# A change to a kernel

A Trainium2 kernel in Tile. Each change is traced through the code before it is run; then its result is given, and at the end why.

## The inputs

From the reference program:

~~~python
D_MODEL = 1024
BATCH = 1
SEQ = 512
DEPTH = 1
DEC_BATCH = 8
DEC_SEQ = 4
PAST_LEN = 4096
PAGE_SIZE = 128
BR_WIDTH = D_MODEL
N_BRANCH = 4
SSD_HEAD_DIM = 64
SSD_HEADS = BR_WIDTH // SSD_HEAD_DIM
SSD_GROUPS = 2
SSD_STATE = 128
SSD_CONV = 4
SSD_CONV_DIM = BR_WIDTH + 2 * SSD_GROUPS * SSD_STATE
S5_GROUP = 16
S5_GROUPS = BR_WIDTH // S5_GROUP
S5_STATE = 64
ML_HEADS = 4
ML_HEAD_DIM = BR_WIDTH // ML_HEADS
MEM_TOKENS = 256
XA_HEADS = 4
XA_HEAD_DIM = BR_WIDTH // XA_HEADS
CHUNK = 64
EPS = 1e-6
IN_SIZES = (BR_WIDTH, SSD_CONV_DIM, SSD_HEADS, BR_WIDTH, BR_WIDTH, BR_WIDTH, BR_WIDTH, BR_WIDTH,
            ML_HEADS, ML_HEADS, BR_WIDTH, BR_WIDTH, BR_WIDTH, BR_WIDTH, N_BRANCH * D_MODEL)
D_IN = sum(IN_SIZES)
kernel_name = 'hybrid_ssd_s5_mlstm_memxattn_step'
_first_inputs = setup_inputs
_narrow_inputs = setup_inputs
~~~

The reference program's inputs, by name, type and shape:

~~~text
x_prompt: float32 [1, 512, 1024]
x_sample: float32 [8, 4, 1024]
mem_prompt: float32 [1, 256, 1024]
cache_mem_k: float32 [1, 8, 256, 4, 256]
cache_mem_v: float32 [1, 8, 256, 4, 256]
state_ssd_conv: float32 [1, 8, 3, 1536]
state_ssd: float32 [1, 8, 16, 64, 128]
state_s5_re: float32 [1, 8, 64, 64]
state_s5_im: float32 [1, 8, 64, 64]
state_mlstm_c: float32 [1, 8, 4, 256, 256]
state_mlstm_n: float32 [1, 8, 4, 256]
state_mlstm_m: float32 [1, 8, 4]
norm_in: float32 [1, 1024]
w_in: float32 [1, 1024, 15896]
b_gate: float32 [1, 4096]
b_igate: float32 [1, 4]
b_fgate: float32 [1, 4]
ssd_conv_w: float32 [1, 4, 1536]
ssd_conv_b: float32 [1, 1536]
ssd_dt_bias: float32 [1, 16]
ssd_a_log: float32 [1, 16]
ssd_d: float32 [1, 16]
ssd_norm: float32 [1, 1024]
s5_a_re: float32 [1, 64, 64]
s5_a_im: float32 [1, 64, 64]
s5_log_dt: float32 [1, 64]
s5_b_re: float32 [1, 64, 64, 16]
s5_b_im: float32 [1, 64, 64, 16]
s5_c_re: float32 [1, 64, 16, 64]
s5_c_im: float32 [1, 64, 16, 64]
s5_d: float32 [1, 1024]
s5_glu_w: float32 [1, 1024, 1024]
s5_glu_b: float32 [1, 1024]
ml_norm: float32 [1, 4, 256]
mem_norm: float32 [1, 1024]
w_mem_kv: float32 [1, 1024, 2048]
w_down: float32 [1, 4, 1024, 1024]
w_out: float32 [1, 1024, 1024]
final_norm: float32 [1024]
~~~

## The kernel

This version passes the check below. Parts that the changes do not touch are left out, as marked.

~~~python
from contextlib import ExitStack
import concourse.bass as bass
import concourse.tile as tile
from concourse import mybir
from concourse.masks import make_identity
from concourse._compat import with_exitstack
F32 = mybir.dt.float32
F32R = mybir.dt.float32r
AF = mybir.ActivationFunctionType
ALU = mybir.AluOpType
AX = mybir.AxisListType
PSUM = bass.MemoryType.PSUM
MUL, ADD, SUB, MAX, MIN = ALU.mult, ALU.add, ALU.subtract, ALU.max, ALU.min
P = 128
D = 1024
TP = 512
NB = 8
TS = 32
NT = TP + TS
HALF = NT // 2
NK = D // P
EPS = 1e-6
NEG = -1.0e30
GSQ = (0.7978845608028654 * 0.044715) ** 0.5
C_Z_SSD, C_XBC, C_DT, C_U, C_Z_S5 = 0, 1024, 2560, 2576, 3600
# ... lines 26 to 32 stand in the diff
    cst = ctx.enter_context(tc.tile_pool(name="cst", bufs=1))
    wp = ctx.enter_context(tc.tile_pool(name="wp", bufs=2))
    psg = ctx.enter_context(tc.tile_pool(name="psg", bufs=2, space=PSUM))
    pst = ctx.enter_context(tc.tile_pool(name="pst", bufs=4, space=PSUM))
    def ctile(shape, name, dt=F32):
        return cst.tile(shape, dt, name=name, tag=name)
# ... lines 39 to 45 left out
    def copy(eng, out, in_):
        if eng is S:
            S.copy(out, in_)
        else:
            eng.tensor_copy(out, in_)
    def tt(eng, out, a, b, op):
        eng.tensor_tensor(out, a, b, op)
    def stt(out, a, s, b, op0, op1):
        V.scalar_tensor_tensor(out, a, s, b, op0, op1)
    def cmul(e1, e2, outr, outi, ar, ai, br, bi, t1, t2):
        tt(e1, outr, ar, br, MUL)
        tt(e2, t1, ai, bi, MUL)
        tt(e1, outr, outr, t1, SUB)
        tt(e2, outi, ar, bi, MUL)
        tt(e1, t2, ai, br, MUL)
        tt(e2, outi, outi, t2, ADD)
    st0 = ctx.enter_context(ExitStack())
    x0 = st0.enter_context(tc.tile_pool(name="x0", bufs=2, side="right", reuse_waits="tile"))
    xn = []
    nrow = x0.tile([P, D], F32, name="nrow", tag="nrow", bufs=1)
    for c in range(5):
        xt = x0.tile([P if c < 4 else TS, D], F32, name="xt", tag=f"xt{c}", bufs=1)
# ... lines 68 to 94 left out
    def rsqrt_col(out, ss, scale):
        p, n = ss.shape
        G.tensor_scalar(out, ss, scale, EPS, MUL, ADD)
        tt(G, out, out, nhalf[0:p, :].to_broadcast([p, n]), ALU.pow)
    mneg = ctile([P, P], "mneg")
    G.memset(mneg, 0.0)
    G.affine_select(out=mneg, in_=mneg, pattern=[[1, P]], compare_op=ALU.is_ge, fill=NEG, base=0, channel_multiplier=-1)
    mnegs = ctile([TS, NB, 4], "mnegs")
    G.affine_select(out=mnegs, in_=mneg[0:TS, 0:TS].rearrange("p (b t) -> p b t", t=4), pattern=[[-4, NB], [0, 4]],
                    compare_op=ALU.is_ge, fill=NEG, base=0, channel_multiplier=1)
    mnegs = mnegs.rearrange("p b t -> p (b t)")
    bmask = ctile([P, NB, TS], "bmask")
    G.memset(bmask, 1.0)
    G.affine_select(out=bmask, in_=bmask, pattern=[[-4, NB], [1, TS]], compare_op=ALU.is_ge, fill=0.0, base=0,
                    channel_multiplier=0)
    G.affine_select(out=bmask, in_=bmask, pattern=[[4, NB], [-1, TS]], compare_op=ALU.is_ge, fill=0.0, base=3,
                    channel_multiplier=0)
    brow = ctile([96, NB], "brow")
    G.memset(brow, 1.0)
    G.affine_select(out=brow[0:TS], in_=brow[0:TS], pattern=[[-4, NB]], compare_op=ALU.is_ge, fill=0.0, base=0,
                    channel_multiplier=1)
    G.affine_select(out=brow[0:TS], in_=brow[0:TS], pattern=[[4, NB]], compare_op=ALU.is_ge, fill=0.0, base=3,
                    channel_multiplier=-1)
    V.tensor_copy(brow[32:64], brow[0:32])
    V.tensor_copy(brow[64:96], brow[0:32])
    e2 = ctile([112, 16], "e2", F32R)
    e2f = x0.tile([112, 16], F32, name="e2f", tag="e2f", bufs=1)
    tt(V, e2f, ident[0:112, 0:16], ident[0:112, 32:48], ADD)
    tt(V, e2f, e2f, ident[0:112, 64:80], ADD)
    tt(V, e2, e2f, ident[0:112, 96:112], ADD)
    xh = ctile([P, NK, NT], "xh", F32R)
# ... lines 126 to 132 stand in the diff
    def halves(t):
        return t.rearrange("p (a t) -> p a t", a=2)
    def unit(w, op, perm=False, raw=None, cols=HALF, nh=2, apart=False):
        if raw is None:
            raw = load(w)
        hi = wp.tile([P, NK, P], F32R, name="whi", tag="whi")
        lo = wp.tile([P, NK, P], F32R, name="wlo", tag="wlo")
# ... lines 140 to 144 left out
        S.copy(hv, rv)
        tt(V, lv, rv, hv.bitcast(F32), SUB)
        ps = psg.tile([P, 2, 512], F32, name="pu", tag="pu")
        xhi, xlo = op
        for a_ in (range(nh) if apart else (range(0, nh),)):
            for k in range(NK):
                for wt, xt, first in ((hi, xhi, k == 0), (hi, xlo, False), (lo, xhi, False)):
                    last = k == NK - 1 and wt is lo
# ... lines 153 to 155 left out
    def zgate(pool, c0, tag="zz", bufs=None):
        pu = unit(wcols(c0), x2)
        z = pool.tile([P, NT], F32, name="zz", tag=tag, bufs=bufs)
        S.activation(halves(z), pu[:, :, 0:HALF], AF.Tanh, scale=0.5)
        stt(halves(z), halves(z), 1.0, pu[:, :, 0:HALF], ADD, MUL)
        return z
    def put(hv, lv, v, scale):
        S.activation(hv, v, AF.Copy, scale=scale)
# ... lines 164 to 170 stand in the diff
            if i < NK:
                pg = unit(wcols(C_G + k * D + i * P), x2)
                g = ev.tile([P, NT], F32, name="gt", tag="gt")
                S.activation(halves(g), pg[:, :, 0:HALF], AF.Tanh, scale=0.5, bias=colh("b_gate", k * NK + i))
# ... lines 175 to 178 left out
            if i > NK:
                return
            g = gq[i - 1]
            pd = unit(I["w_down"][0, k][:, (i - 1) * P:i * P], o2)
            if first:
                stt(halves(merged[:, i - 1, :]), halves(g), 1.0, pd[:, :, 0:HALF], ADD, MUL)
            else:
                stt(halves(g), halves(g), 1.0, pd[:, :, 0:HALF], ADD, MUL)
                tt(G, merged[:, i - 1, :], merged[:, i - 1, :], g, ADD)
            yield
    def step(gen, n=1):
        for _ in range(n):
            next(gen, None)
    for c in range(5):
        n = P if c < 4 else TS
        sq = x0.tile([P, D], F32, name="sq", tag="sq")
        ss = x0.tile([P, 1], F32, name="ss", tag="ss")
        S.activation(sq[0:n], xn[c], AF.Square, accum_out=ss[0:n])
        r = x0.tile([P, 1], F32, name="r", tag="r")
        rsqrt_col(r[0:n], ss[0:n], 1.0 / D)
        stt(xn[c], xn[c], r[0:n], nrow[0:n], MUL, MUL)
        if c < 4:
            for hb in range(2):
# ... lines 202 to 204 left out
                ks_, cs_ = slice(4 * hb, 4 * hb + 4), slice(c * P, (c + 1) * P)
# ... lines 206 to 221 left out
    for nm, n in (("b_gate", 32), ("mem_norm", 8), ("ssd_conv_w", 48), ("ssd_conv_b", 12),
                  ("ssd_norm", 8), ("s5_glu_b", 8)):
        src = I[nm][0]
        if nm == "ssd_conv_w":
            src = src.rearrange("j (k p) -> (j k) p", p=P)
        else:
            src = src.rearrange("(k p) -> k p", p=P)
        dma(rowA[r0:r0 + n, :], src)
        offs[nm] = r0
        r0 += n
    colA = ctile([P, 116], "colA")
    colH = ctile([P, 116], "colH")
    pb = bank("pb")
# ... lines 235 to 239 left out
    dma(rowB[0:8, :], I["ml_norm"][0].rearrange("h (k p) -> (h k) p", p=P))
    sdr = ctile([40, 2], "sdr")
    dma(sdr[32:40, :], I["ssd_d"][0].rearrange("(k h) -> k h", h=2))
    V.tensor_copy(rowB[32:40, :].rearrange("p (h q) -> p h q", h=2), bc(sdr[32:40, :], 2, 64))
    colB = ctile([P, 40], "colB")
    pb = bank("pb")
    T.transpose(pb[:, 0:40], rowB, ident[0:40, 0:40])
    V.tensor_copy(colB, pb[:, 0:40])
    def col(nm, i):
        o = offs[nm] + i
        return colA[:, o:o + 1]
    def colh(nm, i):
        o = offs[nm] + i
        return colH[:, o:o + 1]
# ... lines 254 to 266 stand in the diff
    mlo = xm.tile([P, NK, 256], F32R, name="mlo", tag="mlo")
    xm0c = ExitStack()
    xm0 = xm0c.enter_context(tc.tile_pool(name="xm0", bufs=1, side="right", reuse_waits="tile"))
    for c in range(2):
        xt = xm0.tile([P, D], F32, name="mt", tag="mt", bufs=2)
        dma(xt, I["mem_prompt"][0, c * P:(c + 1) * P, :])
        sc = xm0.tile([P, 2], F32, name="msc", tag="msc")
        sq = xm0.tile([P, D], F32, name="msq", tag="msq")
        S.activation(sq, xt, AF.Square, accum_out=sc[:, 0:1])
        rsqrt_col(sc[:, 0:1], sc[:, 0:1], 1.0 / D)
        V.tensor_scalar(xt, xt, sc[:, 0:1], None, MUL)
        g0 = offs["mem_norm"]
        for hb in range(2):
# ... lines 280 to 282 left out
            ks_ = slice(4 * hb, 4 * hb + 4)
            cs_ = slice(c * P, (c + 1) * P)
            f = xm0.tile([P, 4, P], F32, name="mf", tag="mf")
            tt(V, f, pb.rearrange("p (a t) -> p a t", a=4), bc(colA[:, g0 + 4 * hb:g0 + 4 * hb + 4], 2, P), MUL)
            S.copy(mh[:, ks_, cs_], f)
            tt(V, mlo[:, ks_, cs_], f, mh[:, ks_, cs_].bitcast(F32), SUB)
# ... lines 289 to 313 stand in the diff
    mflat = merged.rearrange("p k t -> p (k t)")
    moff = [0]
    def mtemp(n):
        moff[0] += n
        assert moff[0] <= NK * NT
# ... lines 319 to 328 left out
    s5_loads = [(sdg, I["s5_d"][0].rearrange("(g c) -> g c", c=16)), (ldv[:, 0:2], I["s5_log_dt"][0].rearrange("(a b) -> a b", b=2))]
    for i, nm in enumerate(("re", "im")):
        s5_loads.append((arow[:, i, :], I["s5_a_" + nm][0].rearrange("(a b) n -> a (b n)", b=2)))
        s5_loads.append((bri[:, i], I["s5_b_" + nm][0].rearrange("(a b) n c -> (b n) a c", b=2)))
    for i, nm in enumerate(("re", "im")):
        for b in range(4):
            for g2 in range(2):
                s5_loads.append((crs[i][:, b, g2, :], I["s5_c_" + nm][0].rearrange("(b a h) c n -> b h a c n", b=4, h=2)[b, g2]))
        for q in range(2):
            s5_loads.append((hrs[:, i, q, :], I["state_s5_" + nm][0].rearrange("b (a h) n -> (b a) (h n)", h=2)[q * P:(q + 1) * P, :]))
    mu = mem_units()
    xk = xmc.enter_context(tc.tile_pool(name="xk", bufs=2, side="right", reuse_waits="tile"))
    pacc = pst.tile([P, 512], F32, name="pacc3", tag="bk")
    for b in range(NB):
        step(mu, 2)
        qm = xk.tile([P, 8, TS], F32, name="qmx", tag="qmx")
        tt(G, qm, qs, bc(bmask[:, b, :], 1, 8), MUL)
        kb = xk.tile([P, 2, D], F32, name="kb", tag="kb")
        dma(kb, I["cache_mem_k"][0, b].rearrange("(c p) h d -> p c (h d)", p=P))
        for dst, src in s5_loads[4 * b:4 * b + 4]:
            dma(dst, src)
        for h in range(4):
            kt_ = xk.tile([P, 2, 256], F32, name="kbt", tag="kbt")
# ... lines 352 to 356 left out
            copy(S if h % 2 else V, kt_.rearrange("p a m -> p (a m)"), pb)
            for dt in range(2):
                T.matmul(pacc[32 * h:32 * h + 32, 0:256], qm[:, 2 * h + dt, :], kt_[:, dt, :],
                         start=b == 0 and dt == 0, stop=b == 7 and dt == 1, tile_position=(0, 32 * h))
    xmc.close()
    xv = xac.enter_context(tc.tile_pool(name="xv", bufs=2, side="right", reuse_waits="tile"))
    xp = xac.enter_context(tc.tile_pool(name="xh", bufs=1, side="right", reuse_waits="tile"))
    sc = xv.tile([P, 2], F32, name="xss", tag="xss")
    V.tensor_reduce(sc[:, 0:1], pacc[:, 0:256], AX.X, MAX)
    V.tensor_scalar(sc[:, 0:1], sc[:, 0:1], -1.0 / 16.0, None, MUL)
    ps_ = xv.tile([P, 256], F32, name="pss", tag="pss", bufs=1)
    S.activation(ps_, pacc[:, 0:256], AF.Exp, scale=1.0 / 16.0, bias=sc[:, 0:1], accum_out=sc[:, 1:2])
    V.reciprocal(sc[:, 1:2], sc[:, 1:2])
    V.tensor_scalar(ps_, ps_, sc[:, 1:2], None, MUL)
    pb = bank("pps")
    for m in range(2):
        T.transpose(pb[:, m * P:(m + 1) * P], ps_[:, m * P:(m + 1) * P], ident)
    pts = xv.tile([P, 2, P], F32, name="pts", tag="pts", bufs=1)
# ... lines 375 to 390 stand in the diff
                    c = 2 * hb + a
                    S.activation(pr_[:, c, :], pb[:, a * 256:(a + 1) * 256], AF.Exp, scale=1.0 / 16.0,
                                 bias=sc[:, c:c + 1], accum_out=sc[:, 4 + c:5 + c])
# ... lines 394 to 409 stand in the diff
                y = zz[:, 0:TP]
                tt(V, y, y, pb, MUL)
                put(oh[:, 2 * h + dt, 0:TP], ol[:, 2 * h + dt, 0:TP], y, 0.5)
    s5c = ExitStack()
# ... lines 414 to 432 left out
    def s5_setup():
# ... lines 434 to 482 left out
        for m in (1, 2, 4):
            mr, mi = bc(pwr[:, m, :], 1, m), bc(pwi[:, m, :], 1, m)
# ... lines 485 to 513 left out
        tt(V, fi, fi, w3, SUB)
# ... lines 515 to 517 left out
        cmul(V, G, bbr, bbi, bc(fr, 2, 16), bc(fi, 2, 16), bri[:, 0], bri[:, 1], b1, b2)
        yield
        for cr, dst in zip(crs, (ctr, cti)):
# ... lines 521 to 523 left out
            S.copy(dst.rearrange("p (b a) c -> p b a c", b=4), pc.rearrange("p (b a c) -> p b a c", b=4, c=16))
        yield
        for ri in range(2):
            ph = bank("ph")
            for q in range(2):
                T.transpose(ph[:, q * P:(q + 1) * P], hrs[:, ri, q, :], ident)
            S.copy(h0[:, ri].rearrange("p b a -> p (b a)"), ph[:, 0:256])
        yield
        pd = bank("pd")
        T.transpose(pd[0:16, 0:64], sdg, ident[0:64, 0:64])
# ... lines 534 to 556 stand in the diff
            vb = xv.tile([P, D], F32, name="vb", tag="vb")
            dma(vb, I["cache_mem_v"][0, b, m * P:(m + 1) * P].rearrange("p h d -> p (h d)"))
            for h in range(4):
# ... lines 560 to 566 stand in the diff
    for dt in range(2):
        T.transpose(pb[:, dt * P:(dt + 1) * P], os2[:, dt * P:(dt + 1) * P], ident)
    yv = xv.tile([P, 8, TS], F32, name="yvx", tag="yvx", bufs=1)
    for dt in range(2):
        tt(V, yv.rearrange("p (h a) t -> p a h t", a=2)[:, dt], pb[:, dt * P:(dt + 1) * P].rearrange("p (h t) -> p h t", h=4),
           zs.rearrange("p (h a) t -> p a h t", a=2)[:, dt], MUL)
    put(oh[:, :, TP:NT], ol[:, :, TP:NT], yv, 0.5)
# ... lines 574 to 576 left out
    s5r = s5c.enter_context(tc.tile_pool(name="s5r", bufs=1, side="right", reuse_waits="tile"))
    def s5_in(f):
        pu = unit(wcols(C_U + f * P), x2, perm=True)
# ... lines 580 to 582 left out
        S.copy(uf[:, :, 8:42], pu[:, 0, 0:272].rearrange("p (k s) -> p s k", s=8))
        S.copy(uf[:, :, 42:72], pu[:, 1, 0:240].rearrange("p (k s) -> p s k", s=8))
        us = pu[:, 1, 240:272].rearrange("p (b t) -> p t b", t=4)
# ... lines 586 to 592 left out
    def s5_mats(f):
        gs = slice(4 * f, 4 * f + 4)
# ... lines 595 to 600 left out
        cmul(V, G, bm[:, 0], bm[:, 1], e4(pwr, 8), e4(pwi, 8), bbrf, bbif, q1[:, :, 0:8, :], q2[:, :, 0:8, :])
        bt = s5r.tile([P, 2, 4, P], F32, name="bt", tag="bt")
# ... lines 603 to 607 left out
        cm = s5r.tile([P, 8, 9, 16], F32, name="cm", tag="cm", bufs=2)
        cmv = cm.rearrange("p (a b) l c -> p a b l c", b=2)
# ... lines 610 to 614 left out
        for g2 in range(2):
            pr = slice(64 * g2, 64 * g2 + 64)
            tt(V, cmv[0:64, :, g2], q1[pr], q2[pr], SUB)
# ... lines 618 to 621 left out
        for g2 in range(2):
            pr = slice(64 * g2, 64 * g2 + 64)
            stt(cmv[64:128, :, g2], q1[pr], -1.0, q2[pr], MUL, SUB)
        bbs = s5r.tile([P, 4, 2, 16], F32, name="bbs", tag="bbs")
        for ri, src in enumerate((bbr, bbi)):
            for g2 in range(2):
                V.tensor_copy(bbs[64 * ri:64 * ri + 64, :, g2, :], src[64 * g2:64 * g2 + 64, gs])
        pk = bank("pk")
        for g2 in range(2):
            for a in range(4):
                T.matmul(pk[32 * a:32 * a + 16, g2 * P:(g2 + 1) * P], bbs[:, a, g2, :],
                         cm[:, 2 * a + g2, 0:8, :].rearrange("p l c -> p (l c)"), start=True, stop=True,
                         tile_position=(0, 32 * a))
        kt = s5r.tile([16, 8, P], F32, name="kt", tag="kt")
        for a in range(4):
            copy(S if a % 2 else V, kt[:, 2 * a:2 * a + 2, :].rearrange("p g x -> p (g x)"), pk[32 * a:32 * a + 16, 0:256])
        dk = s5r.tile([16, 8, 16], F32, name="dk", tag="bbs")
        tt(G, dk, bc(ident[0:16, 0:16], 1, 8), bc(d16[:, 8 * f:8 * f + 8], 2, 16), MUL)
        tt(G, kt[:, :, 0:16], kt[:, :, 0:16], dk, ADD)
        tp = s5r.tile([P, 8, P], F32, name="tp", tag="tp", bufs=2)
        G.memset(tp, 0.0)
# ... lines 643 to 649 stand in the diff
        for g in range(8):
            pr = slice(64 * (g % 2), 64 * (g % 2) + 64)
            for ri in range(2):
                T.matmul(pv[ri][pr, (g // 2) * 72:(g // 2) * 72 + 72], bt[:, ri, g // 2, pr], U[:, g, 8:80],
# ... lines 654 to 658 left out
        t1 = s5r.tile([P, 4, 64], F32, name="t1", tag="t1")
        t2 = s5r.tile([P, 4, 64], F32, name="t2", tag="t2")
        tt(V, gr, E[:, 0], vr, MUL)
        tt(V, t1, E[:, 1], vi, MUL)
        tt(G, gr, gr, t1, ADD)
        tt(V, gi, E[:, 0], vi, MUL)
        tt(V, t2, E[:, 1], vr, MUL)
        tt(G, gi, gi, t2, SUB)
# ... lines 667 to 673 left out
        t1 = s5r.tile([P, 4, 64], F32, name="t1", tag="t1")
        t2 = s5r.tile([P, 4, 64], F32, name="t2", tag="t2")
        t3 = s5r.tile([P, 4, 64], F32, name="t3", tag="t3")
        t4 = s5r.tile([P, 4, 64], F32, name="t4", tag="t4")
        tt(V, t1, E[:, 0], gr, MUL)
        tt(G, t2, E[:, 1], gi, MUL)
        tt(V, t3, E[:, 0], gi, MUL)
        tt(G, t4, E[:, 1], gr, MUL)
        for g2 in range(2):
            pr = slice(64 * g2, 64 * g2 + 64)
            tt(V, hsv[0:64, :, g2, 9:73], t1[pr], t2[pr], SUB)
            tt(V, hsv[64:128, :, g2, 9:73], t3[pr], t4[pr], ADD)
            for ri in range(2):
                V.tensor_copy(hsv[64 * ri:64 * ri + 64, :, g2, 0:8], h0[pr, ri, :, gs].rearrange("p b a -> p a b"))
        V.tensor_copy(hp[:, 8 * f:8 * f + 8], hs_[:, :, 72])
        p4 = (bc(pwr[:, 4, gs], 1, NB), bc(pwi[:, 4, gs], 1, NB))
        t1 = s5r.tile([P, NB, 4], F32, name="s1", tag="t1")
        t2 = s5r.tile([P, NB, 4], F32, name="s2", tag="t2")
        hnr, hni = hn[:, 0, :, gs], hn[:, 1, :, gs]
        cmul(V, V, hnr, hni, *p4, h0[:, 0, :, gs], h0[:, 1, :, gs], t1, t2)
# ... lines 694 to 696 left out
    def s5_y(f, U, cm, tp, hs_):
        yj = s5r.tile([P, 8, 72], F32, name="yj", tag="uf")
        for hb in range(2):
            py = bank("py")
            for g4 in range(4):
                g = 4 * hb + g4
                o = py[:, g4 * 72:(g4 + 1) * 72]
                T.matmul(o, tp[:, g, :], U[:, g, 0:72], start=True, stop=False)
                T.matmul(o, cm[:, g, 1:9, :].rearrange("p l c -> p (l c)"), hs_[:, g, 0:72], start=False, stop=True)
            S.copy(yj[:, 4 * hb:4 * hb + 4, :].rearrange("p g k -> p (g k)"), py[:, 0:288])
# ... lines 707 to 711 left out
    def s5_out(f, yt):
        pn = [bank("pn0"), bank("pn1")]
        T.matmul(pn[0][:, 0:272], permid, yt[:, :, 8:42].rearrange("p j k -> p k j"), start=True, stop=True)
        T.matmul(pn[1][:, 0:240], permid, yt[:, :, 42:72].rearrange("p j k -> p k j"), start=True, stop=True)
# ... lines 716 to 728 stand in the diff
    step(gd)
    for f in range(8):
        bt, cm, tp, E = mt_
        hs_ = s5_scan(f, us_[f], bt, E)
# ... lines 733 to 736 left out
        yt = s5_y(f, us_[f], cm, tp, hs_)
        if f < 6:
            us_.append(s5_in(f + 2))
        step(gd, (1, 2, 2, 2, 2, 1, 2, 2)[f])
    s5_out(7, yt)
    ph = bank("pho")
    T.transpose(ph[0:64, 0:P], hp, ident)
    ho = [s5r.tile([P, 4, P], F32, name="ho", tag=t) for t in ("sc1", "sc2")]
    S.copy(ho[0][0:64, 2, :], ph[0:64, 0:P])
    for ri in range(2):
        dma(O[6 + ri][0, 0], ho[0][0:64, 2, 64 * ri:64 * ri + 64])
# ... lines 748 to 750 left out
        S.copy(ho[ri][:, 0:2, :].rearrange("p q n -> p (q n)"), pq[:, 0:256])
        dma(O[13 + ri][0].rearrange("b (a h) n -> (b a) (h n)", h=2).rearrange("(q p) n -> p q n", p=P), ho[ri][:, 0:2, :])
    s5c.close()
    step(gd, 16)
    mid = ctx.enter_context(tc.tile_pool(name="mid", bufs=1, side="right", reuse_waits="tile"))
# ... lines 756 to 758 left out
    TMm = mtile([P, 4, P], "TMm")
# ... lines 760 to 762 left out
    def glu(gl):
# ... lines 764 to 766 left out
            yield
        for i in range(NK):
            pg = unit(I["s5_glu_w"][0][:, i * P:(i + 1) * P], o2)
# ... lines 770 to 776 stand in the diff
                yield
    with tc.tile_pool(name="sd", bufs=1, side="right", reuse_waits="tile") as sd:
        def dtile(shape, name, dt=F32):
# ... lines 780 to 787 left out
        step(gg, 2)
        raw = wp.tile([P, NK, P], F32, name="raw", tag="raw", bufs=3)
        G.memset(raw, 0.0)
        for d0, c0, n in ((0, C_DT, 16), (32, C_I, 4), (64, C_F, 4)):
            dma(raw[:, :, d0:d0 + n], I["w_in"][0][:, c0:c0 + n].rearrange("(k p) c -> p k c", p=P))
        pu = unit(None, x2, raw=raw)
        bcol = dtile([96, 4], "bcol")
        G.memset(bcol, 0.0)
        dma(bcol[0:16, 0:1], I["ssd_dt_bias"][0].rearrange("(h o) -> h o", o=1))
        dma(bcol[32:36, 0:1], I["b_igate"][0].rearrange("(h o) -> h o", o=1))
        dma(bcol[64:68, 0:1], I["b_fgate"][0].rearrange("(h o) -> h o", o=1))
        dma(bcol[0:16, 2:3], I["ssd_a_log"][0].rearrange("(h o) -> h o", o=1))
# ... lines 800 to 803 left out
        sqa = dtile([P, NT], "sqa")
        xs = dtile([P, 8, TS], "xs")
        zs = dtile([P, 8, TS], "zs")
# ... lines 807 to 810 left out
        sdpc = ExitStack()
# ... lines 812 to 817 left out
        def rows():
            with tc.tile_pool(name="sx", bufs=1, side="left", reuse_waits="tile") as sx:
# ... lines 820 to 973 left out
        def conv(ct):
            pu = unit(wcols(C_XBC + ct * P), x2)
# ... lines 976 to 998 left out
        for g in range(2):
# ... lines 1000 to 1004 left out
            for c in range(4):
                sl = slice(c * P, (c + 1) * P)
# ... lines 1007 to 1012 left out
        for j in range(8):
# ... lines 1014 to 1018 left out
            zz = zgate(sr, C_Z_SSD + j * P)
# ... lines 1020 to 1029 left out
            for h2 in range(2):
# ... lines 1031 to 1033 left out
                for c in range(4):
                    sl = slice(c * P, (c + 1) * P)
                    stt(M[:, h2, sl], pb[:, sl], TM[:, c, 32 + h:33 + h], mneg, SUB, MIN)
# ... lines 1037 to 1039 left out
            for c in range(4):
                sl = slice(c * P, (c + 1) * P)
                for h2 in range(2):
                    T.matmul(py[64 * h2:64 * h2 + 64, sl], xd[:, c, h2, :], M[:, h2, sl], start=True, stop=True)
            Y = sr.tile([P, TP], F32, name="Y", tag="Y", bufs=1)
            stt(Y, x, colB[:, 32 + j:33 + j], py, MUL, ADD)
# ... lines 1046 to 1057 left out
            S.copy(fo, pf[:, 0:P])
            dma(O[5][0, 0, 2 * j:2 * j + 2].rearrange("h q n -> (h q) n"), fo)
            pi = bank("pin")
            for c in range(1, 4):
                sl = slice(c * P, (c + 1) * P)
                T.matmul(pi[:, sl], SS[:, c - 1, :], BC[:, 2 + g, sl], start=True, stop=True)
            pe = bank("pea")
            T.matmul(pe[:, P:TP], head_pair(sr, j)[64:112], AH[64:112, P:TP], start=True, stop=True)
            ea = sr.tile([P, 3 * P], F32, name="ea", tag="ea", bufs=1)
# ... lines 1067 to 1079 stand in the diff
            pb = bank("pco")
            for a in range(4):
                T.transpose(pb[0:27, a * P:(a + 1) * P], cgat[:, q * 4 + a, :], ident)
            cvo = sr.tile([27, 512], F32, name="cvo", tag="M", bufs=1)
            S.copy(cvo, pb[0:27, :])
            dma(O[4][0, 0][:, q * 512:(q + 1) * 512], cvo[0:3, :])
            dma(O[11][0].rearrange("b j c -> (b j) c")[:, q * 512:(q + 1) * 512], cvo[3:27, :])
# ... lines 1087 to 1092 left out
        qs, ks, vs = (mq.tile([P, 8, TS], F32, name=n, tag=n) for n in ("qs", "ks", "vs"))
        def ml_qkv(h, dst):
            for t, keep, c0, sc in zip(dst, (qs, ks, vs), (C_Q, C_K, C_V), (1.0, 1.0 / 16.0, 1.0)):
                for dt in range(2):
                    pu = unit(wcols(c0 + h * 256 + dt * P), x2)
                    S.mul(halves(t[:, dt]), pu[:, :, 0:HALF], sc)
# ... lines 1099 to 1104 left out
        for g in range(2):
# ... lines 1106 to 1110 left out
            S.copy(bstk[0:TS, g, :], bf)
            tt(V, bstk[TS:2 * TS, g, :], bf, bstk[0:TS, g, :].bitcast(F32), SUB)
            S.copy(bstk[2 * TS:96, g, :], bf)
            V.tensor_copy(cbs[:, g, :], pb[0:TS, P:P + TS])
        Ms = sr.tile([TS, 16, TS], F32, name="Ms", tag="Ms", bufs=1)
        pb = bank("pms")
# ... lines 1117 to 1141 left out
        for b in range(NB):
# ... lines 1143 to 1149 left out
            for hb in range(2):
                so = sr.tile([P, 4, P], F32, name="so", tag="so", bufs=4)
                dma(so, I["state_ssd"][0, b, 8 * hb:8 * hb + 8].rearrange("(j h) q n -> (h q) j n", h=2))
# ... lines 1153 to 1156 left out
                S.copy(sT.rearrange("p a n -> p (a n)"), pb)
# ... lines 1158 to 1168 left out
                dma(O[12][0, b, 8 * hb:8 * hb + 8].rearrange("(j h) q n -> (h q) j n", h=2), so)
        py = bank("pys")
# ... lines 1171 to 1176 left out
                a = 2 * (j % 2)
                T.matmul(o, yis[:, a:a + 2, :].rearrange("p h q -> p (h q)"), ident[0:TS, 0:TS], start=True, stop=False)
                for h2 in range(2):
                    T.matmul(o[64 * h2:64 * h2 + 64], xds[:, 2 * j + h2, :], Ms[:, 2 * j + h2, :], start=False, stop=True)
# ... lines 1181 to 1191 stand in the diff
        gd = gate_down(0)
        step(gd, 2)
        pb = bank("pss")
        for c in range(5):
            n = P if c < 4 else TS
            T.matmul(pb[0:n, c:c + 1], sqa[:, c * P:c * P + n], ones[:, 0:1], start=True, stop=True)
# ... lines 1198 to 1201 left out
        rsqrt_col(rc, rc, 0.25 / D)
        pb = bank("prb")
        for c in range(4):
            T.matmul(pb[:, c * P:(c + 1) * P], rc[:, c:c + 1].to_broadcast([P, P]), ident, start=True, stop=True)
        rsc = sr.tile([P, NT], F32, name="rsc", tag="rsc", bufs=1)
        S.mul(rsc[:, 0:TP], pb, 0.5)
        pb = bank("prb")
# ... lines 1209 to 1216 stand in the diff
    os_, zs2 = (ml.tile([P, 8, TS], F32, name=n, tag=n) for n in ("os", "zs2"))
    nfin = ml.tile([P, 8], F32, name="nfin", tag="nfin")
    CE = 258
    with tc.tile_pool(name="mlr", bufs=1, side="right", reuse_waits="tile") as mr:
        for h in range(4):
            qh, kh, vh = qkv
            if h < 3:
                qkv = [(mq if h % 2 else mr).tile([P, 2, NT], F32, name=n, tag=n) for n in ("qh", "kh", "vh")]
# ... lines 1225 to 1229 left out
            W = mr.tile([P, TP], F32, name="W", tag="W")
            for c in range(4):
                sl = slice(c * P, (c + 1) * P)
                stt(W[:, sl], pa[:, sl], TMm[:, c, h:h + 1], mneg, ADD, MIN)
            S.activation(W, W, AF.Exp)
            pq = bank("pqk")
            for c in range(4):
                sl = slice(c * P, (c + 1) * P)
# ... lines 1238 to 1243 stand in the diff
                sl = slice(c * P, (c + 1) * P)
                pb = bank("pkv")
# ... lines 1246 to 1260 stand in the diff
                    p2 = bank("pn2")
                    for dt in range(2):
                        T.matmul(p2[:, 0:257], qh[:, dt, sl], cc[:, dt, 0:257], start=dt == 0, stop=dt == 1)
                    stt(nv, p2[:, 0:257], TMm[:, c, 32 + h:33 + h], nv, MUL, ADD)
# ... lines 1265 to 1271 stand in the diff
                        V.tensor_copy(cn[:, dt, 0:257], p3[:, 0:257])
                cc = cn
            dma(O[8][0, 0, h].rearrange("(a p) e -> p a e", p=P), cc[:, :, 0:256])
            V.tensor_copy(nfin[:, 2 * h:2 * h + 2], cc[:, :, 256])
            step(qg, 6)
            den = mr.tile([P, 4], F32, name="den", tag="den")
            stt(den, num[:, :, 256], -1.0, num[:, :, 256], MUL, MAX)
            tt(V, den, den, TMm[:, :, 96 + h], MAX)
# ... lines 1280 to 1282 left out
            to = mr.tile([P, 2, NT], F32, name="to", tag="to")
            sq = mr.tile([P, TP], F32, name="sqm", tag="sqm")
            for dt in range(2):
                pu = unit(wcols(C_O + h * 256 + dt * P), x2)
                S.activation(halves(to[:, dt]), pu[:, :, 0:HALF], AF.Tanh, scale=0.5)
# ... lines 1288 to 1292 left out
                stt(y, y, 1.0, pb, ADD, MUL)
                if dt == 0:
                    S.activation(sq, y, AF.Square)
                else:
                    s2 = mr.tile([P, TP], F32, name="sq2", tag="W")
                    S.activation(s2, y, AF.Square)
# ... lines 1299 to 1302 left out
            rc = mr.tile([P, 4], F32, name="rcm", tag="rcm")
            V.tensor_copy(rc, pb[:, 0:4])
            rsqrt_col(rc, rc, 0.25 / 256.0)
            pr = bank("prb")
            for c in range(4):
                T.matmul(pr[:, c * P:(c + 1) * P], rc[:, c:c + 1].to_broadcast([P, P]), ident, start=True, stop=True)
            for dt in range(2):
                zz = zgate(mr, C_Z_ML + h * 256 + dt * P)
# ... lines 1311 to 1317 stand in the diff
        k3 = stile([96, D], "k3", F32R)
        v3 = stile([96, 4, CE], "v3", F32R)
        vf = stile([TS, 4, CE], "vf")
        kf = ms.tile([TS, 4, 256], F32, name="kf", tag="km")
        G.memset(vf[:, :, 256:258], 1.0)
        for hb in range(2):
# ... lines 1324 to 1328 left out
            hs = slice(2 * hb, 2 * hb + 2)
# ... lines 1330 to 1333 left out
        S.copy(k3[0:TS], kff)
        S.copy(k3[TS:2 * TS], kff)
        tt(V, k3[2 * TS:96], kff, k3[0:TS].bitcast(F32), SUB)
        S.copy(v3[0:TS], vf)
        S.copy(v3[2 * TS:96], vf)
        tt(V, v3[TS:2 * TS], vf, v3[0:TS].bitcast(F32), SUB)
        pb = bank("pqs")
        for h in range(4):
            for dt in range(2):
                T.matmul(pb[0:TS, h * TS:(h + 1) * TS], ks[:, 2 * h + dt, :], qs[:, 2 * h + dt, :], start=dt == 0, stop=dt == 1)
# ... lines 1344 to 1351 left out
        p1 = bank("pi1")
# ... lines 1353 to 1358 left out
        pb = bank("pnr")
# ... lines 1360 to 1364 left out
        for b in range(NB):
# ... lines 1366 to 1369 left out
            for hb in range(2):
# ... lines 1371 to 1378 left out
                for a in range(4):
                    h = 2 * hb + a // 2
                    pb = bank("pcn")
                    T.matmul(pb[:, 0:CE], km[:, (4 * hb + a) * P:(4 * hb + a + 1) * P], v3[:, h, :], start=True, stop=True)
                    stt(cb[:, a, 0:257], cb[:, a, 0:257], dcm[:, 16 + 4 * b + h:17 + 4 * b + h], pb[:, 0:257], MUL, ADD)
                V.tensor_copy(nnew[:, b, 4 * hb:4 * hb + 4], cb[:, :, 256])
                dma(O[15][0, b, 2 * hb:2 * hb + 2].rearrange("h (a p) e -> p (h a) e", p=P), cb[:, :, 0:256])
        pb = bank("pnn")
# ... lines 1387 to 1391 left out
        dma(O[16][0].rearrange("b h (a p) -> (b h a) p", p=P), nr[:, 0, :])
        dma(O[9][0, 0].rearrange("h (a p) -> (h a) p", p=P), nr[0:8, 1, :])
        stt(nm[:, 0:257], pacc[:, 0:257], smc[:, 1:2], nm[:, 0:257], MUL, ADD)
        sc = stile([P, 4], "sc")
        stt(sc[:, 0:1], nm[:, 256:257], -1.0, nm[:, 256:257], MUL, MAX)
        tt(V, sc[:, 0:1], sc[:, 0:1], smc[:, 3:4], MAX)
        V.reciprocal(sc[:, 0:1], sc[:, 0:1])
# ... lines 1399 to 1404 left out
        V.tensor_scalar(hv, hv, sc[:, 0:1], None, MUL)
        hf = stile([P, 256], "hf")
        stt(hf, po[:, 0:256], 1.0, hv, ADD, MUL)
        S.activation(hv, hf, AF.Square, accum_out=sc[:, 1:2])
        rsqrt_col(sc[:, 1:2], sc[:, 1:2], 0.25 / 256.0)
        V.tensor_scalar(hf, hf, sc[:, 1:2], None, MUL)
        ph = bank("phs")
# ... lines 1412 to 1420 stand in the diff
    mlp.__exit__(None, None, None)
    mqp.__exit__(None, None, None)
    take(stag, 0.25)
    for _ in gd:
        pass
    take(merged, 0.5)
    with tc.tile_pool(name="fo", bufs=1, side="right", reuse_waits="tile") as fo:
        fg = fo.tile([P, D], F32, name="fg", tag="fg")
        dma(fg, I["final_norm"].rearrange("(o d) -> o d", o=1).to_broadcast([P, D]))
        xr, xf = (fo.tile([P, 5, D], F32, name=n, tag=n) for n in ("xr", "xf"))
        for c in range(5):
            dma(xr[:, c, :] if c < 4 else xr[0:TS, c, :],
                I["x_prompt"][0, c * P:(c + 1) * P, :] if c < 4 else I["x_sample"].rearrange("b t d -> (b t) d"))
        ss = fo.tile([P, 5, NK], F32, name="fss", tag="fss")
        G.memset(ss, 1.0)
        for i in range(NK):
            end = i == NK - 1
            cols = slice(i * P, (i + 1) * P)
            pu = unit(I["w_out"][0][:, cols], o2, apart=end)
            o = fo.tile([P, NT], F32, name="of", tag="of", bufs=2)
            for a in range(2):
                copy(S if a else V, o[:, a * HALF:(a + 1) * HALF], pu[:, a, 0:HALF])
            for c0, c1 in ((0, 2), (2, 4), (4, 5)) if end else ((0, 4), (4, 5)):
# ... lines 1444 to 1449 left out
                for c in range(c0, c1):
                    sq = fo.tile([P, P], F32, name="fsq", tag="fsq", bufs=4)
                    S.activation(sq[0:n], xr[0:n, c, cols], AF.Square, accum_out=ss[0:n, c, i:i + 1])
                tt(V if end else G, xf[0:n, c0:c1, cols], v, bc(fg[0:n, cols], 1, c1 - c0), MUL)
        sc = fo.tile([P, 5], F32, name="fsc", tag="fsc")
        for c0, c1 in ((0, 2), (2, 5)):
            V.tensor_reduce(sc[:, c0:c1], ss[:, c0:c1], AX.X, ADD)
            rsqrt_col(sc[:, c0:c1], sc[:, c0:c1], 1.0 / D)
            for c in range(c0, c1):
                n = P if c < 4 else TS
                if c % 2:
                    S.activation(xf[0:n, c], xf[0:n, c], AF.Copy, scale=sc[0:n, c:c + 1])
                else:
                    V.tensor_scalar(xf[0:n, c], xf[0:n, c], sc[0:n, c:c + 1], None, MUL)
                dma(O[0][0, c * P:(c + 1) * P, :] if c < 4 else O[1].rearrange("b t d -> (b t) d"), xf[0:n, c])
# ... lines 1465 to 1490 left out
    with _tile.TileContext(nc, schedule_with_timeline_sim=True) as tc:
# ... lines 1492 to 1494 left out
~~~

## The check

Each version is built for the chip and then run in the instruction-level simulator with its race detector on. The run must end, and the outputs must be finite and agree with the reference within bounds. A version can fail by a data race, a semaphore race, a deadlock, NaN or inf, wrong values, a read of memory that it has not written, or a refusal by the build. The simulator fills memory that was never written with NaN and refuses most reads of bytes that still belong to an earlier tile. Tile gives a tile its slot at its first write; tiles of one tag take their slots in the order in which the code first writes them, while other ready work may be reordered; a deadlock over slots is found when the kernel is built.

## Change 1, to the kernel above

~~~diff
--- before.py
+++ after.py
@@ -26,7 +26,7 @@
 C_Q, C_K, C_V, C_I, C_F, C_O, C_Z_ML = 4624, 5648, 6672, 7696, 7700, 7704, 8728
 C_QX, C_ZX, C_G = 9752, 10776, 11800
 @with_exitstack
-def hybrid_kernel(ctx: ExitStack, tc: tile.TileContext, I, O, dbg=None):
+def hybrid_kernel(ctx: ExitStack, tc: tile.TileContext, I, O):
     nc = tc.nc
     V, G, S, T = nc.vector, nc.gpsimd, nc.scalar, nc.tensor
     dma = nc.sync.dma_start
@@ -126,7 +126,7 @@
     xl = ctile([P, NK, NT], "xl", F32R)
     oh = ctile([P, NK, NT], "oh", F32R)
     ol = ctile([P, NK, NT], "ol", F32R)
-    stag = ctile([P, NK, NT], "stag")
+    kst = [cst.tile([P, 2, NT], F32R, name=f"kst{q}", tag=f"st{q}") for q in range(4)]
     merged = ctile([P, NK, NT], "merged")
     x2, o2 = (xh, xl), (oh, ol)
     ev = ctx.enter_context(tc.tile_pool(name="ev", bufs=2))
@@ -164,7 +164,7 @@
         stt(lv, v, scale, hv.bitcast(F32), MUL, SUB)
     def take(src, scale):
         for i in range(NK):
-            put(oh[:, i, :], ol[:, i, :], src[:, i, :], scale)
+            put(oh[:, i, :], ol[:, i, :], src[i], scale)
     def gate_down(k, first=False):
         gq = []
         for i in range(NK + 2):
@@ -254,13 +254,15 @@
     xp0c.close()
     xac = ExitStack()
     xa = xac.enter_context(tc.tile_pool(name="xa", bufs=1, side="right", reuse_waits="tile"))
-    kT = xa.tile([P, 8, 256], F32, name="kT", tag="kT")
-    vT = xa.tile([P, 2, D], F32, name="vT", tag="vT")
+    krow = [kst[i // 2][:, i % 2, 0:512].rearrange("p (r m) -> p r m", r=2) for i in range(NK)]
+    vh, vl = (xa.tile([P, 2, D], F32R, name=n, tag=n) for n in ("vh", "vl"))
     qs = xa.tile([P, 8, TS], F32, name="qxs", tag="qxs")
     zs = xa.tile([P, 8, TS], F32, name="zxs", tag="zxs")
     for i in range(3):
         pu = unit(wcols(C_QX + i * P), x2, raw=qraw[i])
-        S.copy(halves(stag[:, i, :]), pu[:, :, 0:HALF])
+        S.copy(halves(oh[:, i, :]), pu[:, :, 0:HALF])
+        tt(V, halves(ol[:, i, :]), pu[:, :, 0:HALF], halves(oh[:, i, :].bitcast(F32)), SUB)
+        V.tensor_copy(qs[:, i, :], pu[:, 1, 240:272])
     xmc = ExitStack()
     xm = xmc.enter_context(tc.tile_pool(name="xm", bufs=1, side="right", reuse_waits="tile"))
     mh = xm.tile([P, NK, 256], F32R, name="mh", tag="mh")
@@ -289,25 +291,27 @@
     xm0c.close()
     for i in range(3, NK):
         pu = unit(wcols(C_QX + i * P), x2)
-        S.copy(halves(stag[:, i, :]), pu[:, :, 0:HALF])
-    V.tensor_copy(qs, stag[:, :, TP:NT])
+        S.copy(halves(oh[:, i, :]), pu[:, :, 0:HALF])
+        tt(V, halves(ol[:, i, :]), pu[:, :, 0:HALF], halves(oh[:, i, :].bitcast(F32)), SUB)
+        V.tensor_copy(qs[:, i, :], pu[:, 1, 240:272])
     def mem_units():
         for i in range(16):
             pu = unit(I["w_mem_kv"][0][:, i * P:(i + 1) * P], (mh, mlo), cols=256, nh=1)
+            src = xm.tile([P, 256], F32, name="vfm", tag="vfm", bufs=2)
+            S.copy(src, pu[:, 0, 0:256])
             if i < 8:
-                src = kT[:, i, :]
-            else:
-                src = xm.tile([P, 256], F32, name="vfm", tag="vfm", bufs=2)
-            S.copy(src, pu[:, 0, 0:256])
+                S.copy(krow[i][:, 0], src)
+                tt(V, krow[i][:, 1], src, krow[i][:, 0].bitcast(F32), SUB)
             pb = bank("pmo")
             for c in range(2):
                 T.transpose(pb[:, c * P:(c + 1) * P], src[:, c * P:(c + 1) * P], ident)
             pv = pb[:, 0:256].rearrange("p (c d) -> p c d", c=2)
-            if i < 8:
-                mo = xm.tile([P, 2, P], F32, name="mo", tag="mo", bufs=2)
-            else:
-                mo = vT[:, :, (i - 8) * P:(i - 7) * P]
+            mo = xm.tile([P, 2, P], F32, name="mo", tag="mo", bufs=2)
             V.tensor_copy(mo, pv)
+            if i >= 8:
+                cs_ = slice((i - 8) * P, (i - 7) * P)
+                S.copy(vh[:, :, cs_], mo)
+                tt(V, vl[:, :, cs_], mo, vh[:, :, cs_].bitcast(F32), SUB)
             o = O[2 + i // 8][0, 0].rearrange("(c p) h d -> p c (h d)", p=P)
             dma(o[:, :, (i % 8) * P:(i % 8 + 1) * P], mo)
             yield
@@ -375,16 +379,18 @@
     V.tensor_copy(pts.rearrange("p m t -> p (m t)"), pb[:, 0:256])
     def heads_():
         for h in range(4):
-            qx = stag[:, 2 * h:2 * h + 2, :]
-            pr_ = xp.tile([P, 4, 256], F32, name="prb", tag="prb")
-            sc = xp.tile([P, 8], F32, name="xsc", tag="xsc")
+            qrow = slice(2 * h, 2 * h + 2)
+            qx = (oh[:, qrow], ol[:, qrow])
+            pr_ = xp.tile([P, 4, 256], F32, name="prb", tag="prb", bufs=2)
+            sc = xp.tile([P, 8], F32, name="xsc", tag="xsc", bufs=2)
             for hb in range(2):
                 pb = bank("psc")
                 for a in range(2):
                     c = 2 * hb + a
                     for dt in range(2):
-                        T.matmul(pb[:, a * 256:(a + 1) * 256], qx[:, dt, c * P:(c + 1) * P], kT[:, 2 * h + dt, :],
-                                 start=dt == 0, stop=dt == 1)
+                        for j, (rq, rk) in enumerate(((0, 0), (0, 1), (1, 0))):
+                            T.matmul(pb[:, a * 256:(a + 1) * 256], qx[rq][:, dt, c * P:(c + 1) * P], krow[2 * h + dt][:, rk],
+                                     start=dt == 0 and j == 0, stop=dt == 1 and j == 2)
                 V.tensor_reduce(sc[:, 2 * hb:2 * hb + 2], pb.rearrange("p (a m) -> p a m", a=2), AX.X, MAX)
                 V.tensor_scalar(sc[:, 2 * hb:2 * hb + 2], sc[:, 2 * hb:2 * hb + 2], -1.0 / 16.0, None, MUL)
                 for a in range(2):
@@ -394,16 +400,19 @@
             V.reciprocal(sc[:, 4:8], sc[:, 4:8])
             for c in range(4):
                 V.tensor_scalar(pr_[:, c, :], pr_[:, c, :], sc[:, 4 + c:5 + c], None, MUL)
-            pT = xp.tile([P, 2, TP], F32, name="pT", tag="pT")
+            ph, pl = (xp.tile([P, 2, TP], F32R, name=n, tag=n) for n in ("ph", "pl"))
             for m in range(2):
                 pb = bank("ppt")
                 for c in range(4):
                     T.transpose(pb[:, c * P:(c + 1) * P], pr_[:, c, m * P:(m + 1) * P], ident)
-                copy(S if m else V, pT[:, m, :], pb)
+                S.copy(ph[:, m, :], pb)
+                tt(V, pl[:, m, :], pb, ph[:, m, :].bitcast(F32), SUB)
             for dt in range(2):
                 pb = bank("ppv")
+                es = slice(h * 256 + dt * P, h * 256 + (dt + 1) * P)
                 for m in range(2):
-                    T.matmul(pb, vT[:, m, h * 256 + dt * P:h * 256 + (dt + 1) * P], pT[:, m, :], start=m == 0, stop=m == 1)
+                    for j, (v_, p_) in enumerate(((vh, ph), (vh, pl), (vl, ph))):
+                        T.matmul(pb, v_[:, m, es], p_[:, m, :], start=m == 0 and j == 0, stop=m == 1 and j == 2)
                 zz = zgate(xp, C_ZX + h * 256 + dt * P)
                 yield
                 V.tensor_copy(zs[:, 2 * h + dt, :], zz[:, TP:NT])
@@ -534,23 +543,20 @@
         V.tensor_copy(d16, pd[0:16, 0:64])
     hd = heads_()
     pacc = pst.tile([P, 512], F32, name="pacc4", tag="bk")
-    ev_ = stag[:, :, 0:512].rearrange("p f (r a k) -> p r f a k", r=2, a=4)
     def s5_rot(q):
         fs = slice(2 * q, 2 * q + 2)
-        er, ei = ev_[:, 0, fs], ev_[:, 1, fs]
-        V.memset(er[:, :, :, 0:1], 1.0)
-        V.memset(ei[:, :, :, 0:1], 0.0)
+        er, ei = ev_[q][:, 0], ev_[q][:, 1]
+        G.memset(er[:, :, :, 0:1], 1.0)
+        G.memset(ei[:, :, :, 0:1], 0.0)
         for m in range(6):
             n = 1 << m
             t1, t2 = (mflat[:, (2 * q + i) * 256:(2 * q + i) * 256 + 8 * n].rearrange("p (f a k) -> p f a k", f=2, a=4) for i in range(2))
             wm = tuple(bc(pw8[:, ri, m, 8 * q:8 * q + 8].rearrange("p (f a) -> p f a", a=4), 3, n) for ri in range(2))
-            cmul(V, V, er[:, :, :, n:2 * n], ei[:, :, :, n:2 * n], er[:, :, :, 0:n], ei[:, :, :, 0:n], *wm, t1, t2)
+            cmul(G, G, er[:, :, :, n:2 * n], ei[:, :, :, n:2 * n], er[:, :, :, 0:n], ei[:, :, :, 0:n], *wm, t1, t2)
     su = s5_setup()
     for b in range(NB):
         step(hd)
-        step(su, 3)
-        if b > 4:
-            s5_rot(b - 5)
+        step(su, 2)
         pm = xv.tile([P, 8, TS], F32, name="pmx", tag="qmx")
         tt(G, pm, pts.rearrange("p m (h t) -> p (m h) t", h=4), bc(bmask[:, b, :], 1, 8), MUL)
         for m in range(2):
@@ -560,7 +566,12 @@
                 T.matmul(pacc[32 * h:32 * h + 32, 0:256], pm[:, 4 * m + h, :], vb[:, h * 256:(h + 1) * 256],
                          start=b == 0 and m == 0, stop=b == 7 and m == 1, tile_position=(0, 32 * h))
     step(hd, 16)
-    s5_rot(3)
+    step(su, 4)
+    stp = [cst.tile([P, 2, NT], F32, name=f"st{q}", tag=f"st{q}") for q in range(4)]
+    stag = [stp[i // 2][:, i % 2] for i in range(NK)]
+    ev_ = [t[:, :, 0:512].rearrange("p f (r a k) -> p r f a k", r=2, a=4) for t in stp]
+    for q in range(4):
+        s5_rot(q)
     os2 = xv.tile([P, 256], F32, name="os2", tag="pss", bufs=1)
     V.tensor_copy(os2, pacc[:, 0:256])
     pb = bank("pxo")
@@ -643,7 +654,7 @@
         for q in range(8):
             s = 7 - q
             dma(tp[16 * q:16 * q + 16, :, 16 * s:P], kt[:, :, 0:P - 16 * s])
-        return bt, cm, tp, ev_[:, :, f]
+        return bt, cm, tp, ev_[f // 2][:, :, f % 2]
     def s5_scan(f, U, bt, E):
         gs = slice(4 * f, 4 * f + 4)
         pv = [bank("pvr"), bank("pvi")]
@@ -716,13 +727,11 @@
         T.matmul(pn[1][:, 240:272], permid, yt[:, 0:4, 0:8].rearrange("p j b -> p b j"), start=True, stop=True)
         for a in range(2):
             y = pn[a][:, 0:HALF]
-            ga = stag[:, f, a * HALF:(a + 1) * HALF]
+            ga = stag[f][:, a * HALF:(a + 1) * HALF]
             S.activation(ga, y, AF.Square, scale=GSQ)
             stt(ga, ga, 0.7978845608028654, y, ADD, MUL)
             S.activation(ga, ga, AF.Tanh)
             stt(ga, ga, 1.0, y, ADD, MUL)
-        if dbg and "yb" in dbg:
-            dma(dbg["yb"][f * P:(f + 1) * P, :], stag[:, f, :])
     us_, mt_, yt = [s5_in(0)], s5_mats(0), None
     step(gd)
     us_.append(s5_in(1))
@@ -770,7 +779,7 @@
             sg = gl.tile([P, NT], F32, name="sg", tag="sg")
             S.activation(halves(sg), pg[:, :, 0:HALF], AF.Tanh, scale=0.5, bias=colh("s5_glu_b", i))
             stt(sg, sg, 1.0, zq[i], ADD, MUL)
-            tt(G, stag[:, i, :], stag[:, i, :], sg, MUL)
+            tt(G, stag[i], stag[i], sg, MUL)
             yield
             if i < NK - 2:
                 zq.append(zgate(gl, C_Z_S5 + (i + 2) * P, bufs=2))
@@ -1067,13 +1076,11 @@
             S.copy(ea, pe[:, P:TP])
             tt(V, ea, ea, pi[:, P:TP], MUL)
             tt(G, Y[:, P:TP], Y[:, P:TP], ea, ADD)
-            if dbg and "ssdy" in dbg:
-                dma(dbg["ssdy"][j * P:(j + 1) * P, 0:TP], Y)
-            tt(V, stag[:, j, 0:TP], Y, zz[:, 0:TP], MUL)
+            tt(V, stag[j][:, 0:TP], Y, zz[:, 0:TP], MUL)
             if j == 0:
-                S.activation(sqa[:, 0:TP], stag[:, j, 0:TP], AF.Square)
+                S.activation(sqa[:, 0:TP], stag[j][:, 0:TP], AF.Square)
             else:
-                S.activation(Y, stag[:, j, 0:TP], AF.Square)
+                S.activation(Y, stag[j][:, 0:TP], AF.Square)
                 tt(G, sqa[:, 0:TP], sqa[:, 0:TP], Y, ADD)
             step(gd)
         for q in range(3):
@@ -1181,11 +1188,10 @@
         ys = sr.tile([P, 8, TS], F32, name="ys", tag="ys", bufs=1)
         tt(V, ys, xs, bc(colB[:, 32:40], 2, TS), MUL)
         tt(V, ys, ys, py[:, 0:256].rearrange("p (j t) -> p j t", j=8), ADD)
-        if dbg and "ssdy" in dbg:
-            for j in range(8):
-                dma(dbg["ssdy"][j * P:(j + 1) * P, TP:NT], ys[:, j, :])
-        tt(V, stag[:, :, TP:NT], ys, zs, MUL)
-        S.activation(ys, stag[:, :, TP:NT], AF.Square)
+        for q in range(4):
+            qs_ = slice(2 * q, 2 * q + 2)
+            tt(V, stp[q][:, :, TP:NT], ys[:, qs_], zs[:, qs_], MUL)
+            S.activation(ys[:, qs_], stp[q][:, :, TP:NT], AF.Square)
         V.tensor_reduce(sqa[:, TP:NT], ys.rearrange("p j t -> p t j"), AX.X, ADD)
         step(gd, 17)
         step(qg, 6)
@@ -1209,8 +1215,8 @@
         T.matmul(pb[:, 0:TS], rc[0:TS, 4:5].to_broadcast([TS, P]), ident[0:TS, 0:TS], start=True, stop=True)
         S.mul(rsc[:, TP:NT], pb[:, 0:TS], 0.5)
         for i in range(NK):
-            stt(stag[:, i, :], stag[:, i, :], col("ssd_norm", i), rsc, MUL, MUL)
-            put(oh[:, i, :], ol[:, i, :], stag[:, i, :], 1.0)
+            stt(stag[i], stag[i], col("ssd_norm", i), rsc, MUL, MUL)
+            put(oh[:, i, :], ol[:, i, :], stag[i], 1.0)
         srp.__exit__(None, None, None)
     mlp = tc.tile_pool(name="mls", bufs=1, side="right", reuse_waits="tile")
     ml = mlp.__enter__()
@@ -1238,6 +1244,9 @@
                 for dt in range(2):
                     T.matmul(pq[:, sl], kh[:, dt, sl], qh[:, dt, sl], start=dt == 0, stop=dt == 1)
             tt(V, W, W, pq, MUL)
+            Wh, Wl = (mr.tile([P, TP], F32R, name=n, tag=n) for n in ("Wh", "Wl"))
+            S.copy(Wh, W)
+            tt(V, Wl, W, Wh.bitcast(F32), SUB)
             num = mr.tile([P, 4, CE], F32, name="num", tag="num")
             cc = None
             for c in range(4):
@@ -1246,15 +1255,16 @@
                 for dt in range(2):
                     T.transpose(pb[:, dt * P:(dt + 1) * P], kh[:, dt, sl], ident)
                     T.transpose(pb[:, 256 + dt * P:256 + (dt + 1) * P], vh[:, dt, sl], ident)
-                kt_ = mr.tile([P, 256], F32, name="ktk", tag="ktk", bufs=2)
-                vt = mr.tile([P, CE], F32, name="vtk", tag="vtk", bufs=2)
-                vw = mr.tile([P, CE], F32, name="vwk", tag="vwk", bufs=2)
-                S.copy(kt_, pb[:, 0:256])
-                G.memset(vt[:, 256:258], 1.0)
-                V.tensor_copy(vt[:, 0:256], pb[:, 256:512])
-                V.tensor_scalar(vw, vt, TMm[:, c, 64 + h:65 + h], None, MUL)
+                kth, ktl = (mr.tile([P, 256], F32R, name=n, tag=n, bufs=2) for n in ("kth", "ktl"))
+                vth, vtl = (mr.tile([P, CE], F32R, name=n, tag=n, bufs=2) for n in ("vth", "vtl"))
+                put(kth, ktl, pb[:, 0:256], TMm[:, c, 64 + h:65 + h])
+                G.memset(vth[:, 256:258].bitcast(F32), 1.0)
+                G.memset(vtl[:, 256:258].bitcast(F32), 0.0)
+                S.copy(vth[:, 0:256], pb[:, 256:512])
+                tt(V, vtl[:, 0:256], pb[:, 256:512], vth[:, 0:256].bitcast(F32), SUB)
                 p1 = bank("pn1")
-                T.matmul(p1[:, 0:257], W[:, sl], vt[:, 0:257], start=True, stop=True)
+                for j, (w_, v_) in enumerate(((Wh, vth), (Wh, vtl), (Wl, vth))):
+                    T.matmul(p1[:, 0:CE], w_[:, sl], v_, start=j == 0, stop=j == 2)
                 nv = num[:, c, 0:257]
                 S.copy(nv, p1[:, 0:257])
                 if c:
@@ -1265,7 +1275,8 @@
                 cn = mr.tile([P, 2, CE], F32, name="cc", tag="cc", bufs=2)
                 for dt in range(2):
                     p3 = bank("pcu")
-                    T.matmul(p3[:, 0:257], kt_[:, dt * P:(dt + 1) * P], vw[:, 0:257], start=True, stop=True)
+                    for j, (k_, v_) in enumerate(((kth, vth), (kth, vtl), (ktl, vth))):
+                        T.matmul(p3[:, 0:CE], k_[:, dt * P:(dt + 1) * P], v_, start=j == 0, stop=j == 2)
                     if c:
                         stt(cn[:, dt, 0:257], cc[:, dt, 0:257], dcm[:, 4 * c + h:4 * c + h + 1], p3[:, 0:257], MUL, ADD)
                     else:
@@ -1311,7 +1322,7 @@
                 V.tensor_copy(zs2[:, 2 * h + dt, :], zz[:, TP:NT])
                 y = to[:, dt, 0:TP]
                 stt(y, y, colB[:, 2 * h + dt:2 * h + dt + 1], zz[:, 0:TP], MUL, MUL)
-                tt(V, stag[:, 2 * h + dt, 0:TP], y, pr, MUL)
+                tt(V, stag[2 * h + dt][:, 0:TP], y, pr, MUL)
     with tc.tile_pool(name="mss", bufs=1, side="right", reuse_waits="tile") as ms:
         def stile(shape, name, dt=F32):
             return ms.tile(shape, dt, name=name, tag=name)
@@ -1412,9 +1423,8 @@
         for dt in range(2):
             T.transpose(ph[:, dt * P:(dt + 1) * P], hf[:, dt * P:(dt + 1) * P], ident)
         tt(V, zs2, zs2, bc(colB[:, 0:8], 2, TS), MUL)
-        for dt in range(2):
-            tt(V, stag[:, :, TP:NT].rearrange("p (h a) t -> p a h t", a=2)[:, dt], ph[:, dt * P:(dt + 1) * P].rearrange("p (h t) -> p h t", h=4),
-               zs2.rearrange("p (h a) t -> p a h t", a=2)[:, dt], MUL)
+        for h in range(4):
+            tt(V, stp[h][:, :, TP:NT], ph[:, 0:256].rearrange("p (d h t) -> p h d t", d=2, h=4)[:, h], zs2[:, 2 * h:2 * h + 2], MUL)
         step(gd, 17)
         gd = gate_down(2)
         step(gd, 2)
~~~

### Trace

1. The diff, hunk by hunk.
- `dbg` leaves the signature.
- `stag` (cst, [P,8,544] F32) becomes four `kst` tiles [P,2,544] F32R, tags `st0..st3`.
- `take` reads `src[i]` instead of `src[:, i, :]`.
- `kT`, `vT` go; `krow` views into `kst` and F32R `vh`, `vl` arrive; the query units write `oh`, `ol`, `qs`.
- `mem_units` writes hi/lo K into `krow`, hi/lo V into `vh`/`vl`.
- `heads_` uses three F32R products for scores and for PV, with `ph`, `pl` and double `prb`, `xsc`.
- `s5_rot` moves to GpSimd and after the loop; `su` steps drop from 3 to 2 per trip plus 4.
- `stp` (F32, tags `st0..st3`), the list `stag` and the list `ev_` are made there.
- `s5_mats` switches to `ev_[f // 2]`; `s5_out`, `glu`, the SSD block, the sample columns and the norm loop switch to `stag[i]` or `stp[q]`.
- The mLSTM part gets `Wh/Wl`, `kth/ktl`, `vth/vtl`, and products of width CE.
- The sample mLSTM result is written per head into `stp[h]`.

2. Slots of `st{q}`. Pool `cst` has bufs=1, so `stp[q]` takes its slot only after `kst[q]` has its last access. Writers of `krow[i]`: `S.copy(krow[i][:, 0], src)` and the `tt` after it, i = 0..7. Each `b` does `step(mu, 2)`, so i = 0,1 at b=0, i = 6,7 at b=3 and i = 14,15 at b=7. Readers: that `tt`, which reads `krow[i][:, 0]`, and the score matmuls of `heads_`. The printed body yields once per (h, dt), 8 times in all. The loop steps 8 times and `step(hd, 16)` ends it. The first write to `stp[0]` is `G.memset(er[:, :, :, 0:1], 1.0)`, written after that. No reader of `kst` follows the first write of `stp`, so no slot cycle arises. `krow` takes columns 0:512 as 2 × 256, row i in tile i // 2; that fits in 544.

3. Does `put` into `oh` destroy queries still to be read? Head h reads `oh[:, 2h:2h+2]` at columns 0..511 in its score matmuls. It writes `oh[:, 2h+dt, 0:TP]` only after them in the text. At h=1 the rows read are 2,3 and head 0 wrote rows 0,1; at h=3 the rows are 6,7. The sample columns were copied out earlier by `V.tensor_copy(qs[:, i, :], pu[:, 1, 240:272])`: token 512 is 272 + 240 in half 1, so the range is right. Tile orders these accesses by its dependency tracking. The suspicion closes.

4. Hi/lo products. The scores run (0,0),(0,1),(1,0) for dt 0,1; start at dt=0,j=0, stop at dt=1,j=2, one group of six at a time. At a=1 a new start falls in the same bank after group a=0 is complete. The Trainium skill (PSUM) says such a start clears bits and not data, so the finished columns keep their values. PV also has six products over m. Dropping only lo·lo is a small numerical loss.

5. `vh` by name. `mem_units` and `heads_` hold the outer `vh` through the closure. The same scope later runs `qh, kh, vh = qkv`. That rebinding comes after both generators have finished, so each read in `heads_` sees the F32R tile. V blocks: i = 8..15 fill columns 0..1023 of `vh` and `vl`. Units 8..15 run at b = 4..7, before the first `step(hd)`. All bytes are written.

6. `s5_rot`. `t[:, :, 0:512]` viewed as `p r f a k` gives [P,2,2,4,64]. `ev_[q][:, 0]` is [P,2,4,64], f spanning two rows. The doubling m=0..5 fills k = 1, then 2:4, up to 32:64. `ev_[f // 2][:, :, f % 2]` is [P,2,4,64], and `E[:, 0]` is [P,4,64], matching `t1`. The `cmul(G, G, ...)` operands are all SBUF, so the rule against GpSimd touching PSUM is kept. `su` gets 16 + 4 = 20 steps against 24. The number of its yields lies in left-out lines, so this stays undecided and is given no weight.

7. mLSTM. The decay weight moves from V to K: `put(kth, ktl, pb[:, 0:256], TMm[...])`. The product sum of w·k·v is unchanged, and column 256 of `vth` is 1, so the normaliser sum is also unchanged. `v_` has 258 columns, 256 and 257 being set by memset in `vth` and `vtl`; 258 × 4 = 1032 bytes fits a bank. `Wh`, `Wl` are written before the matmuls. The `mr` pool grows by about 6 KiB (4 for `Wh/Wl`, 2 for `kth/ktl`); its total cannot be formed from the printed lines.

8. Per-head sample write: `ph[:, 0:256].rearrange("p (d h t) -> p h d t", d=2, h=4)[:, h]` is [P,2,32]. `stp[h][:, :, TP:NT]` is [P,2,32] and `zs2[:, 2h:2h+2]` likewise. Row 2h+d of the old layout is tile h, row d. The SSD version with `ys[:, qs_]` has the same shape. Both match.

9. Callers of `take`. The new body is `put(oh[:, i, :], ol[:, i, :], src[i], scale)`. `take(stag, 0.25)` passes the list: `stag[i]` is `stp[i // 2][:, i % 2]`, [128,544]. That is right.
The other printed caller is `take(merged, 0.5)` after `for _ in gd`. No hunk touches it. `merged = ctile([P, NK, NT], "merged")` is unchanged context, and `gate_down` still indexes it as `merged[:, i - 1, :]`. Is `merged` perhaps turned into a list before the call? The previous `take` used `src[:, i, :]` on it, which needs a tile of three dims, and no hunk rebinds the name. So it is still the tile.

10. Following `merged[i]` at i=0. The first index picks the partition, so `merged[0]` is partition 0 alone, with 8 × 544 = 4352 elements. `put` then issues `S.activation(hv, v, AF.Copy, scale=scale)` with `hv = oh[:, 0, :]`, which is [128,544], 69632 elements. The input is [8,544] if the index drops the dim, or [1,8,544] if it keeps it. In neither reading do the shapes agree. The Trainium skill (SBUF) states that a compute operand takes its partitions from dim 0 of its pattern, stepping one row of the tensor, and that the instruction carries a single active-channel count. A [8,544] view whose dim 0 steps 544 elements inside a row breaks the first; a one-partition input against a 128-partition output breaks the second. The `stt` behind it repeats the mismatch.

11. Weighing. Slots, aliasing of `oh`, the F32R groups, the rotation table and the regrouped writes all hold on the printed lines. The `merged[i]` read is certain on every schedule, since it arises when the Python code is traced, before any simulation. The forecast is a refusal at build by the operand shape check of the activation in `put`. Were the mismatch somehow let through, the final projection would get wrong inputs. The space growth is a lesser possibility and would also end in the build.

Verdict before the run: the build refuses it (chance of passing: 4 in 100).

### Result

The version was refused by the build.

~~~text
AssertionError: activation partition size mismatch: AP[0] has 128 partitions, AP[1] has 8 partitions
  line 1502, in kernel: hybrid_kernel(tc, ins, outs)
  line 1436, in hybrid_kernel: take(merged, 0.5)
  line 167, in take: put(oh[:, i, :], ol[:, i, :], src[i], scale)
  line 163, in put: S.activation(hv, v, AF.Copy, scale=scale)
~~~

## Trying a fix

Steps 9 and 10 found it. The message's 128 partitions belong to `hv`; its 8 belong to `merged[0]`, the index-dropping reading, reached through `take(merged, 0.5)`. The caller must supply eight [128,544] rows; changing `take` back would break `take(stag, 0.25)`, which passes a list correctly.

~~~diff
--- before.py
+++ after.py
@@ -1434,5 +1434,5 @@
     for _ in gd:
         pass
-    take(merged, 0.5)
+    take([merged[:, i, :] for i in range(NK)], 0.5)
     with tc.tile_pool(name="fo", bufs=1, side="right", reuse_waits="tile") as fo:
         fg = fo.tile([P, D], F32, name="fg", tag="fg")
~~~

Each list entry keeps all 128 partitions and 544 columns, so both operations in `put` agree in shape. The patch adds no tile and no bytes. The refusal came while the code was traced, so slot scheduling, races and values are still untested. The least certain point is whether 20 steps finish `s5_setup`, whose yields are left out. The slot handover from `kst` to `stp` follows the last printed reader, so a pass is likely. Chance of passing: 80 in 100.

The patched version passed the check.

The run confirms that list entries sliced from `merged` satisfy `put` and that the rest of change 1 agrees with the reference within the check's bounds; the patched version was not run on a chip. The patch cures the fault for the check, adds no ordering and gives up nothing of change 1. The 20 steps sufficed for `s5_setup` here. Its yields are not all left out, as the try has it: three are printed, and any others stand in left-out lines. No other printed caller of `take` needs mending.

## Why change 1 failed

The rule that decides is the builder's assertion, as the message words it: the output and the input of an activation must have the same partition count. Before change 1, `src[:, i, :]` in `take` protected both printed calls, because the leading slice kept every partition of a [P, NK, NT] tile.

On a chip. The build refuses this version, so no program exists and nothing reaches a chip.

The trace in hindsight. The forecast of a refusal at build by the shape check in `put` was right. Steps 9 and 10 decided it: one checked both printed callers of `take`, the other carried the index to the activation. Step 10 left two shapes open; the message bears out [8,544]. Step 6 left the yields of `su` undecided and step 7 left the total of `mr` open. The patched version keeps the 20 steps and the larger pool, and its pass shows that both serve for the check.

To carry over. When a helper changes from slicing a tile (`src[:, i, :]`) to indexing a list (`src[i]`), check what every caller passes, including callers outside the hunks. A tile still accepts the index, but it then selects a partition.
